# A change to a kernel

A Trainium2 kernel in Tile. Each change is traced through the code before it is run; then its result is given, and at the end why.

## The inputs

From the reference program:

~~~python
D_MODEL = 2048
BATCH = 1
SEQ = 128
DEPTH = 2
DEC_BATCH = 1
DEC_SEQ = 512
PAST_LEN = 256
GRID_W = 64
N_MIXERS = 2
N_ATTN_LAYERS = (DEPTH + 1) // 2
N_LRU_LAYERS = DEPTH // 2
HEAD_DIM = 128
N_HEADS = D_MODEL // HEAD_DIM
N_KV_HEADS = N_HEADS // 4
Q_PER_KV = N_HEADS // N_KV_HEADS
ATTN_WIDTH = N_HEADS * HEAD_DIM
KV_WIDTH = N_KV_HEADS * HEAD_DIM
AXIS_DIM = HEAD_DIM // 2
ROPE_THETA = 10000.0
Q_BLOCK = 128
LRU_WIDTH = D_MODEL
LRU_BLOCKS = 8
LRU_BLOCK_DIM = LRU_WIDTH // LRU_BLOCKS
CONV_WIDTH = 4
CONV_LEFT = (CONV_WIDTH - 1) // 2
CONV_RIGHT = CONV_WIDTH - 1 - CONV_LEFT
RG_C = 8.0
EPS = 1e-6
kernel_name = 'hybrid_dit_gqa_rglru_step'
F32 = jnp.float32
_drawn_inputs = setup_inputs
def setup_inputs(seed: int = 0) -> dict:
    key = jax.random.key(seed)
    ks = jax.random.split(key, 24)
    def nrm(k, shape, std):
        return std * jax.random.normal(k, shape, F32)
    a0 = jax.random.uniform(ks[22], (N_LRU_LAYERS, 2, LRU_WIDTH), F32, minval=0.9, maxval=0.999)
    s = a0 ** (1.0 / RG_C)
    lru_lambda = jnp.log(s) - jnp.log1p(-s)
    in_w = ATTN_WIDTH + 2 * KV_WIDTH + ATTN_WIDTH
    return {
        'x_prompt': nrm(ks[0], (BATCH, SEQ, D_MODEL), 1.0),
        'x_sample': nrm(ks[1], (DEC_BATCH, DEC_SEQ, D_MODEL), 1.0),
        'c': nrm(ks[2], (DEC_BATCH, D_MODEL), 1.0),
        'cache_k': nrm(ks[3], (DEC_BATCH, N_ATTN_LAYERS, PAST_LEN, N_KV_HEADS, HEAD_DIM), 1.0),
        'cache_v': nrm(ks[4], (DEC_BATCH, N_ATTN_LAYERS, PAST_LEN, N_KV_HEADS, HEAD_DIM), 1.0),
        'state_lru': nrm(ks[5], (DEC_BATCH, N_LRU_LAYERS, 2, LRU_WIDTH), 0.5),
        'c_ctx': nrm(ks[6], (D_MODEL,), 1.0),
        'w_mod': nrm(ks[7], (DEPTH, D_MODEL, 3 * D_MODEL), 0.5 * D_MODEL ** -0.5),
        'b_mod': nrm(ks[8], (DEPTH, 3 * D_MODEL), 0.01),
        'g_pre': 1.0 + nrm(ks[9], (DEPTH, D_MODEL), 0.05),
        'g_post': 1.0 + nrm(ks[10], (DEPTH, D_MODEL), 0.05),
        'w_in_attn': nrm(ks[11], (N_ATTN_LAYERS, D_MODEL, in_w), D_MODEL ** -0.5),
        'q_norm': 1.0 + nrm(ks[12], (N_ATTN_LAYERS, HEAD_DIM), 0.05),
        'k_norm': 1.0 + nrm(ks[13], (N_ATTN_LAYERS, HEAD_DIM), 0.05),
        'w_out_attn': nrm(ks[14], (N_ATTN_LAYERS, ATTN_WIDTH, D_MODEL), ATTN_WIDTH ** -0.5),
        'w_in_lru': nrm(ks[15], (N_LRU_LAYERS, D_MODEL, 2 * LRU_WIDTH), D_MODEL ** -0.5),
        'conv_w': nrm(ks[16], (N_LRU_LAYERS, CONV_WIDTH, LRU_WIDTH), CONV_WIDTH ** -0.5),
        'conv_b': nrm(ks[17], (N_LRU_LAYERS, LRU_WIDTH), 0.01),
        'w_rg_a': nrm(ks[18], (N_LRU_LAYERS, 2, LRU_BLOCKS, LRU_BLOCK_DIM, LRU_BLOCK_DIM), LRU_BLOCK_DIM ** -0.5),
        'b_rg_a': nrm(ks[19], (N_LRU_LAYERS, 2, LRU_WIDTH), 0.01),
        'w_rg_x': nrm(ks[20], (N_LRU_LAYERS, 2, LRU_BLOCKS, LRU_BLOCK_DIM, LRU_BLOCK_DIM), LRU_BLOCK_DIM ** -0.5),
        'b_rg_x': nrm(ks[21], (N_LRU_LAYERS, 2, LRU_WIDTH), 0.01),
        'lru_lambda': lru_lambda,
        'w_out_lru': nrm(ks[23], (N_LRU_LAYERS, LRU_WIDTH, D_MODEL), LRU_WIDTH ** -0.5),
    }
def setup_inputs(seed=0):
    import zlib
    import numpy as np
    out = dict(_drawn_inputs(seed))
    spreads = {}
    factors = {'g_post': 2.7, 'q_norm': 8.0, 'b_rg_a': 38.689, 'b_rg_x': 8.0}
    for name, (base, spread) in spreads.items():
        noise = np.random.default_rng([zlib.crc32(name.encode()), seed]).standard_normal(out[name].shape)
        drawn = base * np.exp(spread * noise) if base else spread * noise
        out[name] = __import__('jax').numpy.asarray(drawn.astype(out[name].dtype))
    for name, factor in factors.items():
        out[name] = (out[name] * factor).astype(out[name].dtype)
    return out
~~~

## The kernel

This version passes the check below.

~~~python
import math
from contextlib import ExitStack
import concourse.bass as bass
import concourse.tile as tile
from concourse import mybir
from concourse.masks import make_identity
from concourse._compat import with_exitstack
F32 = mybir.dt.float32
F32R = mybir.dt.float32r
BF16 = mybir.dt.bfloat16
AF = mybir.ActivationFunctionType
ALU = mybir.AluOpType
AX = mybir.AxisListType
PSUM = bass.MemoryType.PSUM
D = 2048
KT = 16
NL = 512
NP = 128
TW = 644
TH = TW // 2
PO = 514
TE = PO + NP
TOFF = [0, 128, 256, 384, PO]
PAIRS = [(0, 1), (2, 3), (4,)]
NH = 16
NKV = 4
HD = 128
EPS = 1e-6
QSCALE = HD ** -0.5
NORM = "dadad"
AHEAD = 3
QV = (1, 2, 3)
QO = (2, 2, 3)
PB = 4
GATE2 = (1, 2, 5)
GATE1 = (3, 4, 5, 6)
NB1 = 2
LAST = [[(0, 1)], [(2, 3), (4,)]]
@with_exitstack
def hybrid_step(ctx: ExitStack, tc: tile.TileContext, i, o):
    nc = tc.nc
    V, S, G, PE, SY = nc.vector, nc.scalar, nc.gpsimd, nc.tensor, nc.sync
    mult, add, sub = ALU.mult, ALU.add, ALU.subtract
    def pool(name, bufs, space=None, stack=None):
        kw = {} if space is None else {"space": space}
        return (stack or ctx).enter_context(
            tc.tile_pool(name=name, bufs=bufs, reuse_waits="tile", **kw))
    cst = pool("cst", 1)
    actp = pool("actp", 1)
    rawp = pool("rawp", 4)
    ring = pool("ring", 3)
    small = pool("small", 2)
    pss = ExitStack()
    ps = pool("psA", 2, PSUM, stack=pss)
    psG = pool("psG", 1, PSUM, stack=pss)
    g_s = [tc.dram_tile([128, TW], F32, name=f"g_s{h}") for h in range(NH)]
    q_s = tc.dram_tile([NL + NP, D], F32, name="q_s")
    k_s = tc.dram_tile([NL + NP, 512], F32, name="k_s")
    v_s = tc.dram_tile([NL + NP, 512], F32, name="v_s")
    x1_s = [tc.dram_tile([128, D], F32, name=f"x1_s{m}") for m in range(5)]
    y_s = [tc.dram_tile([128, TW], F32, name=f"y_s{k}") for k in range(KT)]
    def ps1():
        return ps.tile([128, 512], F32, name="p1", tag="p1")
    def psd():
        return ps.tile([128, 2, 512], F32, name="pd", tag="pd")
    hi = actp.tile([128, KT, TW], F32R, name="hi")
    lo = actp.tile([128, KT, TW], F32R, name="lo")
    for t in (hi, lo):
        for a, b in ((NL, PO), (TE, TW)):
            G.memset(t[:, :, a:b].bitcast(F32), 0.0)
    ident = cst.tile([128, 128], F32, name="ident")
    make_identity(nc, ident)
    ones = cst.tile([128, 128], F32R, name="ones")
    V.memset(ones.bitcast(F32), 1.0)
    sel = cst.tile([128, 2, 2], F32R, name="sel")
    V.memset(sel.bitcast(F32), 0.0)
    for c in range(2):
        V.memset(sel[:, c, c:c + 1].bitcast(F32), 1.0)
    sel4 = cst.tile([128, 2], F32, name="sel4")
    V.tensor_reduce(sel4, ident.rearrange("p (j q) -> p q j", q=32)[:, :2], axis=AX.X, op=add)
    def load_cols(name, parts, n_cols=128):
        rows = cst.tile([128, 128], F32, name="vr", tag="vr", bufs=2)
        r = 0
        for ap in parts:
            n = ap.shape[0]
            SY.dma_start(rows[r:r + n], ap)
            r += n
        p = ps1()
        PE.transpose(p[:, :r], rows[:r], ident[:r, :r])
        t = cst.tile([128, n_cols], F32, name=name)
        V.tensor_copy(t[:, :r], p[:, :r])
        return t
    def fold(ap):
        return ap.rearrange("(a f) -> a f", f=128)
    def fold2(ap):
        return ap.rearrange("l (a f) -> (l a) f", f=128)
    VD = load_cols("VD", [fold(i["c"][0]), fold(i["c_ctx"])], 32)
    cT = cst.tile([128, KT, 2], F32, name="cT")
    sg = small.tile([128, 32], F32, name="sg", tag="sg")
    S.activation(sg, VD, AF.Sigmoid)
    V.tensor_tensor(cT.rearrange("p k c -> p c k"), VD.rearrange("p (c k) -> p c k", c=2),
                    sg.rearrange("p (c k) -> p c k", c=2), op=mult)
    ce = cst.tile([128, 32], F32, name="ce")
    ct = cst.tile([128, 32], F32, name="ct")
    def lam_setup():
        lam = VC[:, 64:96]
        n = small.tile([128, 32], F32, name="ln", tag="l0")
        e = small.tile([128, 32], F32, name="le", tag="l1")
        w = small.tile([128, 32], F32, name="lw", tag="l2")
        p = small.tile([128, 32], F32, name="lp", tag="l3")
        V.tensor_scalar(n, lam, -1.0, None, op0=mult)
        V.tensor_tensor(n, n, lam, op=ALU.max)
        S.activation(e, n, AF.Exp, scale=-1.0)
        V.tensor_scalar(w, e, 2.0, None, op0=add)
        V.reciprocal(w, w)
        V.tensor_tensor(w, w, e, op=mult)
        V.tensor_tensor(e, w, w, op=mult)
        V.tensor_scalar(p, e, 1.0 / 19, 1.0 / 17, op0=mult, op1=add)
        for j in (15, 13, 11, 9, 7, 5, 3, 1):
            V.tensor_tensor(p, p, e, op=mult)
            V.tensor_scalar(p, p, 1.0 / j, None, op0=add)
        V.tensor_tensor(p, p, w, op=mult)
        V.tensor_scalar(n, lam, 0.0, None, op0=ALU.min)
        V.scalar_tensor_tensor(n, p, -2.0, n, op0=mult, op1=add)
        V.tensor_scalar(ce, n, 8.0, None, op0=mult)
        V.tensor_scalar(ct, n, -4.0, None, op0=mult)
    def rstd_of(ss, n, count, tag):
        v = small.tile([128, n], F32, name="rv", tag=tag + "v")
        r = small.tile([128, n], F32, name="rr", tag=tag + "r")
        a = small.tile([128, n], F32, name="ra", tag=tag + "a")
        V.tensor_scalar(v, ss, 1.0 / count, EPS, op0=mult, op1=add)
        S.activation(a, v, AF.Sqrt)
        V.reciprocal(r, a)
        V.tensor_tensor(a, v, r, op=mult)
        V.tensor_tensor(a, a, r, op=mult)
        V.tensor_scalar(a, a, -0.5, 1.5, op0=mult, op1=add)
        V.tensor_tensor(r, r, a, op=mult)
        return r
    shift = [cst.tile([128, KT, 2], F32, name=f"shift{l}") for l in range(2)]
    scale = [cst.tile([128, KT, 2], F32, name=f"scale{l}") for l in range(2)]
    def load_w(w, row0, nk, col0, n):
        raw = rawp.tile([128, 2048], F32, name="raw", tag="raw")
        rows = w[row0:row0 + nk * 128, col0:col0 + n].rearrange("(k p) n -> p k n", p=128)
        SY.dma_start(raw[:, :nk * n].rearrange("p (k n) -> p k n", k=nk), rows)
        return raw
    def split_w(src):
        n = src.shape[1]
        wh = ring.tile([128, 1024], F32R, name="wh", tag="wh")[:, :n]
        wl = ring.tile([128, 1024], F32R, name="wl", tag="wl")[:, :n]
        with tc.high_priority():
            S.copy(wh, src)
            V.tensor_tensor(wl, src, wh.bitcast(F32), op=sub)
        return wh, wl
    def mm3(out, ah, al, bh, bl, first, last):
        PE.matmul(out, ah, bh, start=first, stop=False)
        PE.matmul(out, ah, bl, start=False, stop=False)
        PE.matmul(out, al, bh, start=False, stop=last)
    def gemm_nat(w, col0, after=None, pairs=PAIRS):
        acc = [psd() for _ in pairs]
        for kb in range(4):
            raw = load_w(w, kb * 512, 4, col0, 512)
            for half in range(2):
                wh, wl = split_w(raw[:, half * 1024:half * 1024 + 1024])
                for (a, ms), k2 in [(x, y) for x in zip(acc, pairs) for y in range(2)]:
                    k = kb * 4 + half * 2 + k2
                    bh, bl = wh[:, k2 * 512:k2 * 512 + 512], wl[:, k2 * 512:k2 * 512 + 512]
                    for j, m in enumerate(ms):
                        mm3(a[:, j], hi[:, k, TOFF[m]:TOFF[m] + 128], lo[:, k, TOFF[m]:TOFF[m] + 128],
                            bh, bl, k == 0, k == KT - 1)
            if after:
                after()
        return acc
    def gemm_T_cols(outs, w, col0, t, after, first):
        for kb in range(2):
            raw = load_w(w, kb * 1024, 8, col0, 256)
            for half in range(2):
                wh, wl = split_w(raw[:, half * 1024:half * 1024 + 1024])
                for f in range(2):
                    for k4 in range(4):
                        k = kb * 8 + half * 4 + k4
                        c = slice(k4 * 256 + f * 128, k4 * 256 + f * 128 + 128)
                        PE.matmul(outs[f], wh[:, c], hi[:, k, t], start=(k == 0 and first[f]), stop=False,
                                  skip_group_check=True)
                        PE.matmul(outs[f], wh[:, c], lo[:, k, t], start=False, stop=False, skip_group_check=True)
                        PE.matmul(outs[f], wl[:, c], hi[:, k, t], start=False, stop=(k == KT - 1),
                                  skip_group_check=True)
            after()
    def gemm_T_part(acc, raw, k0):
        for half in range(2):
            wh, wl = split_w(raw[:, half * 1024:half * 1024 + 1024])
            for f in range(2):
                a = acc[f]
                for k4 in range(4):
                    k = k0 + half * 4 + k4
                    c = slice(k4 * 256 + f * 128, k4 * 256 + f * 128 + 128)
                    for h in range(2):
                        t = slice(h * TH, h * TH + TH)
                        mm3(a[:, h, :TH], wh[:, c], wl[:, c], hi[:, k, t], lo[:, k, t], k == 0, k == KT - 1)
    def gemm_T(w, col0, after=None):
        acc = [psd(), psd()]
        for kb in range(2):
            gemm_T_part(acc, load_w(w, kb * 1024, 8, col0, 256), kb * 8)
            if after:
                after()
        return acc
    w_in = i["w_in_attn"][0]
    xs = ExitStack()
    pa = pool("pa", 1, stack=xs)
    def x_rows(m):
        return i["x_sample"][0, m * 128:m * 128 + 128] if m < 4 else i["x_prompt"][0]
    xn = [pa.tile([128, D], F32, name=f"xn{m}") for m in range(5)]
    c32 = pa.tile([128, KT, 32], F32, name="c32")
    G.memset(c32, 0.0)
    G.tensor_copy(c32[:, :, :2], cT)
    vacc = [psG.tile([128, len(ms), 512], F32, name=f"pg{j}", tag=f"pg{j}") for j, ms in enumerate(PAIRS)]
    def load_x(m):
        ssx = small.tile([128, 1], F32, name="ssx", tag="ssx")
        junk = pa.tile([128, D], BF16, name="junk", tag="junk")
        S.activation(junk, xn[m], AF.Square, accum_out=ssx)
        rx = rstd_of(ssx, 1, D, "rx")
        V.tensor_scalar(xn[m], xn[m], rx, None, op0=mult)
    def gemv0(fb, kb, pm):
        raw = rawp.tile([128, 2048], F32, name="raw", tag="raw")
        r4 = raw.rearrange("p (k a n) -> p k a n", k=4, a=2)
        for a in range(2):
            SY.dma_start(r4[:, :, a], i["w_mod"][0, kb * 512:kb * 512 + 512,
                                                 a * D + fb * 256:a * D + fb * 256 + 256]
                         .rearrange("(k p) n -> p k n", p=128))
        for j in range(4):
            PE.matmul(pm[32 * j:32 * j + 32], c32[:, kb * 4 + j], raw[:, j * 512:j * 512 + 512],
                      start=(kb == 0), stop=(kb == 3))
    def row0(pm):
        row = pa.tile([128, 512], F32, name="row", tag="row", bufs=1)
        S.copy(row, pm)
        return row
    def cols0(fb, pm, row):
        pc = pm[:, :8]
        for b in range(4):
            PE.matmul(pc[:, 2 * b:2 * b + 2], row[:, b * 128:b * 128 + 128], sel4, start=True, stop=True)
        kt = fb * 2
        tmp = small.tile([128, 2, 2, 2], F32, name="mt", tag="mt")
        bm = VA[:, 32:64].rearrange("p (a k) -> p a k", a=2)[:, :, kt:kt + 2]
        V.tensor_tensor(tmp, pc.rearrange("p (a f c) -> p a f c", a=2, f=2),
                        bm.unsqueeze(3).to_broadcast([128, 2, 2, 2]), op=add)
        V.scalar_tensor_tensor(scale[0][:, kt:kt + 2], tmp[:, 1], 1.0,
                               VA[:, kt:kt + 2].unsqueeze(2).to_broadcast([128, 2, 2]), op0=add, op1=mult)
        V.tensor_copy(shift[0][:, kt:kt + 2], tmp[:, 0])
    def put(k, c, src, t):
        sc, sh = scale[0][:, k, c:c + 1], shift[0][:, k, c:c + 1]
        n = t.stop - t.start
        v = pa.tile([128, NL], F32, name="v", tag="v", bufs=2)
        S.activation(hi[:, k, t], src, AF.Identity, scale=sc, bias=sh)
        S.activation(v[:, :n], src, AF.Identity, scale=sc, bias=sh)
        V.tensor_tensor(lo[:, k, t], v[:, :n], hi[:, k, t].bitcast(F32), op=sub)
    def x_t(k):
        p = ps1()
        for m in range(4):
            PE.transpose(p[:, m * 128:m * 128 + 128], xn[m][:, k * 128:k * 128 + 128], ident)
        return p
    def load_wv(fb):
        w = pa.tile([128, 1024], F32, name="wv", tag="wv", bufs=2)
        SY.dma_start(w.rearrange("p (k n) -> p k n", k=2),
                     w_in[fb * 256:fb * 256 + 256, 2560:3072].rearrange("(k p) n -> p k n", p=128))
        return w
    def v_part(fb, k2, toks, w):
        k = fb * 2 + k2
        for m in toks:
            t = slice(TOFF[m], TOFF[m] + 128)
            b = slice(k2 * 512, k2 * 512 + 512)
            mm3(vacc[m // 2][:, m % 2], hi[:, k, t], lo[:, k, t], w[0][:, b], w[1][:, b], k == 0, k == KT - 1)
    VA = load_cols("VA", [fold2(i["g_pre"]), fold2(i["b_mod"])])
    with tc.manual_schedule():
        for m in range(5):
            SY.dma_start(xn[m], x_rows(m))
        for m in range(5):
            load_x(m)
        wv = None
        for n in range(9):
            now = n < 8
            if now:
                pm = ps.tile([128, 512], F32, name="pm", tag="pm", bufs=1)
                gemv0(n, 0, pm)
                wn = load_wv(n)
            if n:
                v_part(n - 1, 0, (0, 1), wv)
            if now:
                gemv0(n, 1, pm)
            if n:
                v_part(n - 1, 0, (2, 3), wv)
            if now:
                gemv0(n, 2, pm)
            if n:
                v_part(n - 1, 0, (4,), wv)
            if now:
                xt = [x_t(n * 2 + f) for f in range(2)]
                wn = split_w(wn)
                gemv0(n, 3, pm)
                row = row0(pm)
            if n:
                v_part(n - 1, 1, (0, 1), wv)
            if now:
                cols0(n, pm, row)
            if n:
                v_part(n - 1, 1, (2, 3, 4), wv)
            if now:
                for f in range(2):
                    put(n * 2 + f, 0, xt[f], slice(0, NL))
                p = ps1()
                for f in range(2):
                    PE.transpose(p[:, f * 128:f * 128 + 128], xn[4][:, (n * 2 + f) * 128:(n * 2 + f) * 128 + 128],
                                 ident)
                for f in range(2):
                    put(n * 2 + f, 1, p[:, f * 128:f * 128 + 128], slice(PO, TE))
                wv = wn
    VB = load_cols("VB", [fold2(i["conv_w"][0]), fold(i["conv_b"][0])], 80)
    VC = load_cols("VC", [fold2(i["b_rg_a"][0]), fold2(i["b_rg_x"][0]), fold2(i["lru_lambda"][0]),
                          fold2(i["state_lru"][0, 0])])
    xs.close()
    xs = ExitStack()
    pb = pool("pb", 1, stack=xs)
    def gemv():
        for part in range(2):
            for half in range(2):
                acc = [pb.tile([128, 1024], F32, name=f"ga{c}", tag=f"ga{c}") for c in range(2)]
                for kb in range(8):
                    w = rawp.tile([128, 2048], F32, name="raw", tag="raw")
                    w2 = w.rearrange("p (k n) -> p k n", k=2)
                    SY.dma_start(w2, i["w_mod"][1, kb * 256:kb * 256 + 256,
                                                part * D + half * 1024:part * D + half * 1024 + 1024]
                                 .rearrange("(k p) n -> p k n", p=128))
                    for k2 in range(2):
                        k = kb * 2 + k2
                        for c in range(2):
                            if k == 0:
                                V.tensor_scalar(acc[c], w2[:, k2], cT[:, k, c:c + 1], None, op0=mult)
                            else:
                                V.scalar_tensor_tensor(acc[c], w2[:, k2], cT[:, k, c:c + 1], acc[c],
                                                       op0=mult, op1=add)
                    yield
                pd_ = psd()
                for c in range(2):
                    ah, al = split_w(acc[c])
                    for j, x in enumerate((ah, al)):
                        for b in range(2):
                            PE.matmul(pd_[:2, b], sel[:, c], x[:, b * 512:b * 512 + 512], start=(c + j == 0),
                                      stop=(c + j == 2))
                row = pb.tile([2, 2, 512], F32, name="row", tag="row")
                S.copy(row, pd_[:2])
                for k in range(8):
                    PE.transpose(pd_[:, 0, 2 * k:2 * k + 2], row[:, k // 4, (k % 4) * 128:(k % 4) * 128 + 128],
                                 ident[:2, :2])
                kt = half * 8
                src = pd_[:, 0, :16].rearrange("p (k c) -> p c k", c=2)
                bcol = VA[:, 80 + part * 16 + kt:80 + part * 16 + kt + 8].unsqueeze(1).to_broadcast([128, 2, 8])
                if part == 0:
                    V.tensor_tensor(shift[1][:, kt:kt + 8].rearrange("p k c -> p c k"), src, bcol, op=add)
                else:
                    tmp = small.tile([128, 2, 8], F32, name="gt", tag="gt")
                    V.tensor_tensor(tmp, src, bcol, op=add)
                    gp = VA[:, 16 + kt:16 + kt + 8].unsqueeze(1).to_broadcast([128, 2, 8])
                    V.scalar_tensor_tensor(scale[1][:, kt:kt + 8].rearrange("p k c -> p c k"), tmp, 1.0,
                                           gp, op0=add, op1=mult)
    gv = gemv()
    credit = [0.0]
    def background():
        credit[0] += 32 / 36
        while credit[0] >= 1:
            credit[0] -= 1
            next(gv, None)
    tab = {}
    for nm in ("rope_cos", "rope_sin"):
        t = pb.tile([128, 4, 128], F32, name=nm)
        SY.dma_start(t, i[nm].rearrange("(m p) d -> p m d", p=128))
        tab[nm] = t
    gains, ropeC, ropeS = {}, {}, {}
    for nm in ("q", "k"):
        g = pb.tile([128, 128], F32, name=f"gain_{nm}")
        src = i[nm + "_norm"]
        SY.dma_start(g, src[0:1, :].to_broadcast([128, 128]))
        if nm == "q":
            V.tensor_scalar(g, g, QSCALE, None, op0=mult)
        gains[nm] = g
        C = pb.tile([128, 4, 128], F32, name=f"ropeC_{nm}")
        V.tensor_tensor(C, tab["rope_cos"], g.unsqueeze(1).to_broadcast([128, 4, 128]), op=mult)
        Sn = pb.tile([128, 4, 2, 2, 32], F32, name=f"ropeS_{nm}")
        s5 = tab["rope_sin"].rearrange("p m (a h e) -> p m a h e", a=2, h=2)
        g4 = g.rearrange("p (a h e) -> p a h e", a=2, h=2)
        for m in range(4):
            for h in range(2):
                V.tensor_tensor(Sn[:, m, :, h], s5[:, m, :, h], g4[:, :, 1 - h], op=mult)
        ropeC[nm], ropeS[nm] = C, Sn
    def norm_rope(acc, nm, dst, extra=None):
        for a, ms in zip(acc, PAIRS):
            n = len(ms)
            qf = pb.tile([128, 2, 512], F32, name="qf", tag="qf", bufs=2)
            qs = pb.tile([128, 2, 512], F32, name="qs", tag="qs", bufs=2)
            S.copy(qf[:, :n], a[:, :n])
            S.activation(qs[:, :n], a[:, :n], AF.Square)
            ss = small.tile([128, 8], F32, name="ss", tag="ss")
            nh = n * 4
            V.tensor_reduce(ss[:, :nh], qs[:, :n].rearrange("p m (h d) -> p (m h) d", d=128), axis=AX.X, op=add)
            r = rstd_of(ss[:, :nh], nh, HD, f"rq{n}")
            qv = qf[:, :n].rearrange("p m (h d) -> p (m h) d", d=128)
            V.tensor_tensor(qv, qv, r.unsqueeze(2).to_broadcast([128, nh, 128]), op=mult)
            if ms[0] < 4:
                t2 = pb.tile([128, 2, 512], F32, name="t2", tag="t2")
                for j, m in enumerate(ms):
                    q3 = qf[:, j].rearrange("p (h d) -> p h d", d=128)
                    V.tensor_tensor(qs[:, j].rearrange("p (h d) -> p h d", d=128), q3,
                                    ropeC[nm][:, m].unsqueeze(1).to_broadcast([128, 4, 128]), op=mult)
                    q5 = qf[:, j].rearrange("p (h a f e) -> p h a f e", h=4, a=2, f=2)
                    t5 = t2[:, j].rearrange("p (h a f e) -> p h a f e", h=4, a=2, f=2)
                    for f in range(2):
                        V.tensor_tensor(t5[:, :, :, f], q5[:, :, :, 1 - f],
                                        ropeS[nm][:, m, :, f].unsqueeze(1).to_broadcast([128, 4, 2, 32]), op=mult)
                V.tensor_tensor(qs, qs, t2, op=add)
            else:
                V.tensor_tensor(qs[:, 0].rearrange("p (h d) -> p h d", d=128),
                                qf[:, 0].rearrange("p (h d) -> p h d", d=128),
                                gains[nm].unsqueeze(1).to_broadcast([128, 4, 128]), op=mult)
                if extra is not None:
                    G.dma_start(extra, qs[:, 0])
            G.dma_start(dst[ms[0] * 128:ms[0] * 128 + n * 128].rearrange("(m p) n -> p m n", p=128), qs[:, :n])
    def g_evac(acc, gb):
        for f in range(2):
            th = pb.tile([128, 2, 512], F32, name="qs", tag="qs", bufs=2)
            gg = pb.tile([128, 2, 512], F32, name="qf", tag="qf", bufs=2)
            S.activation(th[:, :, :TH], acc[f][:, :, :TH], AF.Tanh, scale=0.5)
            V.scalar_tensor_tensor(gg[:, :, :TH], th[:, :, :TH], 1.0, acc[f][:, :, :TH], op0=add, op1=mult)
            G.dma_start(g_s[gb * 2 + f].rearrange("p (h t) -> p h t", h=2), gg[:, :, :TH])
    for a, ms in zip(vacc, PAIRS):
        n = len(ms)
        vf = pb.tile([128, 2, 512], F32, name="qf", tag="qf", bufs=2)
        (V.tensor_copy if ms[0] == 2 else S.copy)(vf[:, :n], a[:, :n])
        G.dma_start(v_s[ms[0] * 128:ms[0] * 128 + n * 128].rearrange("(m p) n -> p m n", p=128), vf[:, :n])
        if ms[0] == 4:
            G.dma_start(o["new_cache_v"], vf[:, 0])
    pss.close()
    ps = pool("ps", 4, PSUM, stack=pss)
    norm_rope(gemm_nat(w_in, 2048, background), "k", k_s, o["new_cache_k"])
    for n in range(4):
        norm_rope(gemm_nat(w_in, n * 512, background), "q", q_s[:, n * 512:n * 512 + 512])
    for gb in range(8):
        g_evac(gemm_T(w_in, 3072 + gb * 256, background), gb)
    for _ in gv:
        pass
    lam_setup()
    xs.close()
    pss.close()
    xs = ExitStack()
    pc_ = pool("pc", 1, stack=xs)
    psS = pool("psS", 2, PSUM, stack=xs)
    psH = pool("psH", 4, PSUM, stack=xs)
    def pst():
        return psS.tile([128, 2, 512], F32, name="sp", tag="sp")
    def psh():
        return psH.tile([128, 512], F32, name="ph", tag="ph")
    def attn_kv(j):
        c = slice(j * 128, j * 128 + 128)
        raw = rawp.tile([128, 2048], F32, name="raw", tag="raw")
        kx = raw[:, :896].rearrange("p (t d) -> p t d", d=128)
        vx = pc_.tile([128, 7, 128], F32, name="vx", tag="vx")
        for x, cache, scr in ((kx, "cache_k", k_s), (vx, "cache_v", v_s)):
            SY.dma_start(x[:, 0:2], i[cache][0, 0, :, j, :].rearrange("(t p) d -> p t d", p=128))
            SY.dma_start(x[:, 2:7], scr[:, c].rearrange("(t p) d -> p t d", p=128))
        kh = pc_.tile([128, 896], F32R, name="kh", tag="kh", bufs=2)
        kl = pc_.tile([128, 896], F32R, name="kl", tag="kl", bufs=2)
        for a, e in ((0, 4), (4, 7)):
            p = psh()
            n = (e - a) * 128
            for t in range(a, e):
                PE.transpose(p[:, (t - a) * 128:(t - a) * 128 + 128], kx[:, t], ident)
            d = slice(a * 128, e * 128)
            S.copy(kh[:, d], p[:, :n])
            V.tensor_tensor(kl[:, d], p[:, :n], kh[:, d].bitcast(F32), op=sub)
        return kh, kl, vx
    def attn_v(j):
        kh, kl, vx = kvs[j]
        vh = pc_.tile([128, 7, 128], F32R, name="vh", tag="vh")
        vl = pc_.tile([128, 7, 128], F32R, name="vl", tag="vl")
        S.copy(vh, vx)
        G.tensor_tensor(vl, vx, vh.bitcast(F32), op=sub)
        vs[j] = (vh, vl)
    def attn_q(h):
        raw = rawp.tile([128, 2048], F32, name="raw", tag="raw")
        qx = raw[:, :640].rearrange("p (t d) -> p t d", t=5)
        SY.dma_start(qx, q_s[:, h * 128:h * 128 + 128].rearrange("(t p) d -> p t d", p=128))
        gt = raw[:, 640:640 + TW]
        SY.dma_start(gt, g_s[h])
        qh = ring.tile([128, 1024], F32R, name="wh", tag="wh")
        ql = ring.tile([128, 1024], F32R, name="wl", tag="wl")
        qs_[h] = qh, ql, gt, raw[:, 640 + TW:640 + TW + 512], qx
    def attn_qt(h, a, e):
        qh, ql, _, _, qx = qs_[h]
        p = psh()
        for m in range(a, e):
            PE.transpose(p[:, (m - a) * 128:(m - a) * 128 + 128], qx[:, m], ident)
        d = slice(a * 128, e * 128)
        n = (e - a) * 128
        S.copy(qh[:, d], p[:, :n])
        V.tensor_tensor(ql[:, d], p[:, :n], qh[:, d].bitcast(F32), op=sub)
    def softmax(sv, n, P, eng):
        mx = small.tile([128, 2], F32, name="mx", tag="mx", bufs=4)
        sm = small.tile([128, 2], F32, name="sm", tag="sm", bufs=4)
        rs = small.tile([128, 2], F32, name="rs", tag="rs", bufs=4)
        V.tensor_reduce(mx[:, :n], sv, axis=AX.XY if n == 1 else AX.X, op=ALU.max, negate=True)
        for j in range(n):
            src, dst = (sv, P) if n == 1 else (sv[:, j], P[:, j])
            S.activation(dst, src, AF.Exp, bias=mx[:, j:j + 1], accum_out=sm[:, j:j + 1])
        V.reciprocal(rs[:, :n], sm[:, :n])
        for j in range(n):
            dst = P if n == 1 else P[:, j]
            if eng == "a":
                S.activation(dst, dst, AF.Copy, scale=rs[:, j:j + 1])
            elif eng == "p":
                G.tensor_scalar(dst, dst, rs[:, j:j + 1], None, op0=mult)
            else:
                V.tensor_scalar(dst, dst, rs[:, j:j + 1], None, op0=mult)
    kvs, vs, qs_, live = {}, {}, {}, {}
    def stage_s(it):
        h, m = it
        j = h // 4
        kh, kl = kvs[j][:2]
        qh, ql = qs_[h][:2]
        sp = pst()
        P = pc_.tile([128, 2, 384], F32, name="P", tag="P", bufs=PB)
        live[it] = P
        if m < 4:
            t = slice(m * 128, m * 128 + 128)
            for b in range(2):
                ks = slice(b * 384, b * 384 + 384)
                mm3(sp[:, b, :384], qh[:, t], ql[:, t], kh[:, ks], kl[:, ks], True, True)
            softmax(sp[:, :, :384], 1, P, NORM[m])
        else:
            for e in range(2):
                qh, ql = qs_[h - 1 + e][:2]
                mm3(sp[:, e, :128], qh[:, 512:640], ql[:, 512:640], kh[:, 768:896], kl[:, 768:896], True, True)
            softmax(sp[:, :, :128], 2, P[:, :, :128], NORM[4])
    pts = {}
    def stage_t(it):
        h, m = it
        P = live.pop(it)
        if m in (0, 2, 4):
            pts["h"] = pc_.tile([128, 6, 256], F32R, name="pth", tag="pth", bufs=2)
            pts["l"] = pc_.tile([128, 6, 256], F32R, name="ptl", tag="ptl", bufs=2)
        pth, ptl = pts["h"], pts["l"]
        if m < 4:
            qc = slice((m % 2) * 128, (m % 2) * 128 + 128)
            for b in range(2):
                pt = psh()
                for c in range(3):
                    PE.transpose(pt[:, c * 128:c * 128 + 128], P[:, b, c * 128:c * 128 + 128], ident)
                src = pt[:, :384].rearrange("p (c q) -> p c q", q=128)
                dh, dl = pth[:, b * 3:b * 3 + 3, qc], ptl[:, b * 3:b * 3 + 3, qc]
                S.copy(dh, src)
                V.tensor_tensor(dl, src, dh.bitcast(F32), op=sub)
        else:
            pt = psh()
            for e in range(2):
                PE.transpose(pt[:, e * 128:e * 128 + 128], P[:, e, :128], ident)
            S.copy(pth[:, 0], pt[:, :256])
            V.tensor_tensor(ptl[:, 0], pt[:, :256], pth[:, 0].bitcast(F32), op=sub)
        return pth, ptl
    pos = {}
    def stage_v(it, pth, ptl):
        h, m = it
        vh, vl = vs[h // 4]
        if m in (0, 2):
            return
        if m in (1, 4):
            pos[h] = psh()
        po = pos[h]
        if m < 4:
            c = (m // 2) * 256
            for kt in range(6):
                mm3(po[:, c:c + 256], vh[:, kt], vl[:, kt], pth[:, kt], ptl[:, kt], kt == 0, kt == 5)
        else:
            mm3(po[:, :256], vh[:, 6], vl[:, 6], pth[:, 0], ptl[:, 0], True, True)
        if m < 3:
            return
        yv = qs_[h][3]
        if m == 3:
            V.scalar_tensor_tensor(yv, po, 0.5, qs_[h][2][:, :512], op0=mult, op1=mult)
            S.copy(hi[:, h, :512], yv)
            G.tensor_tensor(lo[:, h, :512], yv, hi[:, h, :512].bitcast(F32), op=sub)
        else:
            h0 = h - 1
            for e in range(2):
                V.scalar_tensor_tensor(yv[:, e * 128:e * 128 + 128], po[:, e * 128:e * 128 + 128], 0.5,
                                       qs_[h0 + e][2][:, PO:TE], op0=mult, op1=mult)
            y2 = yv[:, :256].rearrange("p (h t) -> p h t", h=2)
            S.copy(hi[:, h0:h0 + 2, PO:TE], y2)
            V.tensor_tensor(lo[:, h0:h0 + 2, PO:TE], y2, hi[:, h0:h0 + 2, PO:TE].bitcast(F32), op=sub)
    items = []
    for h in range(NH):
        items += [(h, m) for m in range(4)]
        if h % 2:
            items.append((h, 4))
    done = {}
    kvs[0] = attn_kv(0)
    attn_q(0)
    attn_qt(0, 0, 4)
    attn_qt(0, 4, 5)
    def step_s(n):
        if n < len(items):
            stage_s(items[n])
    def step_t(n):
        if 0 <= n - AHEAD < len(items):
            done[n - AHEAD] = stage_t(items[n - AHEAD])
    def step_v(n):
        a = n - AHEAD - 1
        if 0 <= a < len(items):
            h, m = items[a]
            if m == 0 and h % 4 == 0:
                attn_v(h // 4)
            stage_v((h, m), *done.pop(a))
    def step_q(n):
        if n >= len(items):
            return
        h, m = items[n]
        nxt = h + 1
        if nxt < NH:
            if m == 3 and h % 4 == 3:
                kvs[nxt // 4] = attn_kv(nxt // 4)
            q0, q1, q2 = QO if h % 2 else QV
            if m == q0:
                attn_q(nxt)
            if m == q1:
                attn_qt(nxt, 0, 4)
            if m == q2:
                attn_qt(nxt, 4, 5)
    for n in range(len(items) + AHEAD + 1):
        for f in (step_s, step_t, step_v, step_q):
            f(n)
    xs.close()
    ps = pool("ps2", 4, PSUM)
    gpool = pool("gpool", 1)
    def gate_cols(l, ps_, Gs):
        for n in range(4):
            c0 = 2 * D + n * 512
            acc = gpool.tile([128, 2, 512], F32, name="ga", tag="ga")
            gp = gpool.tile([128, 512], F32, name="gp", tag="gp")
            SY.dma_start(gp, i["g_post"][l:l + 1, n * 512:n * 512 + 512].to_broadcast([128, 512]))
            G.memset(acc, 0.0)
            for c in range(2):
                SY.dma_start(acc[0:1, c], i["b_mod"][l:l + 1, c0:c0 + 512])
            for kb in range(4):
                raw = load_w(i["w_mod"][l], kb * 512, 4, c0, 512)
                for k4 in range(4):
                    for c in range(2):
                        V.scalar_tensor_tensor(acc[:, c], raw[:, k4 * 512:k4 * 512 + 512],
                                               cT[:, kb * 4 + k4, c:c + 1], acc[:, c], op0=mult, op1=add)
                yield
            Gc = ps_[0].tile([128, 2, 512], F32, name="Gc", tag="Gc", bufs=2)
            pg = psd()
            ah, al = split_w(acc.rearrange("p c n -> p (c n)"))
            for c in range(2):
                PE.matmul(pg[:, c], ones, ah[:, c * 512:c * 512 + 512], start=True, stop=False)
                PE.matmul(pg[:, c], ones, al[:, c * 512:c * 512 + 512], start=False, stop=True)
            V.tensor_tensor(Gc, pg, gp.unsqueeze(1).to_broadcast([128, 2, 512]), op=mult)
            Gs.append(Gc)
    def drain(g):
        for _ in g:
            pass
    def out_proj(w, p, gc, Gs, finish, late=None, double=()):
        oG = p.tile([128, 5, D], F32, name="oG")
        ss = p.tile([128, 5, 4], F32, name="sso")
        rest = iter(())
        kb = [0]
        def after():
            kb[0] += 1
            for _ in range(2 if kb[0] in double else 1):
                next(gc, None)
            next(rest, None)
            if late:
                late(kb[0])
        for n in range(4):
            cs = slice(n * 512, n * 512 + 512)
            for grp in ([PAIRS] if n < 3 else LAST):
                acc = gemm_nat(w, n * 512, after, pairs=grp)
                drain(rest)
                Gc = Gs[n]
                for a, ms in zip(acc, grp):
                    k, c = len(ms), ms[0] // 4
                    V.tensor_tensor(oG[:, ms[0]:ms[0] + k, cs], a[:, :k],
                                    Gc[:, c].unsqueeze(1).to_broadcast([128, k, 512]), op=mult)
                    for j, m in enumerate(ms):
                        S.activation(a[:, j], a[:, j], AF.Square, accum_out=ss[:, m, n:n + 1])
                if n == 3:
                    rest = finish(grp, oG, ss)
        return rest
    def post_rstd(ms, ss):
        k = len(ms)
        st = small.tile([128, 2], F32, name="sst", tag="sst")
        V.tensor_reduce(st[:, :k], ss[:, ms[0]:ms[0] + k], axis=AX.X, op=add)
        return rstd_of(st[:, :k], k, D, f"ro{k}")
    def x1_tile(m, oG, r, j, src):
        raw = rawp.tile([128, 2048], F32, name="raw", tag="raw")
        SY.dma_start(raw, src)
        V.scalar_tensor_tensor(raw, oG[:, m], r[:, j:j + 1], raw, op0=mult, op1=add)
        return raw
    xs = ExitStack()
    pd = pool("pd", 1, stack=xs)
    def finish0(grp, oG, ss):
        rs = [post_rstd(ms, ss) for ms in grp]
        for ms, r in zip(grp, rs):
            for j, m in enumerate(ms):
                xt = x1_tile(m, oG, r, j, x_rows(m))
                G.dma_start(x1_s[m], xt)
                sx = small.tile([128, 1], F32, name="sx", tag="sx")
                S.activation(oG[:, m], xt, AF.Square, accum_out=sx)
                r1 = rstd_of(sx, 1, D, "r1")
                V.tensor_scalar(oG[:, m], xt, r1, None, op0=mult)
                if m:
                    yield
        for ms in grp:
            n, c, t0 = len(ms), ms[0] // 4, TOFF[ms[0]]
            nk = 8 // n
            t = slice(t0, t0 + n * 128)
            for kb in range(KT // nk):
                p = psd()
                pv = p.rearrange("p b n -> p (b n)").rearrange("p (k j t) -> p k j t", k=nk, j=n)
                for k in range(nk):
                    kk = kb * nk + k
                    for j, m in enumerate(ms):
                        PE.transpose(pv[:, k, j], oG[:, m, kk * 128:kk * 128 + 128], ident)
                v = pd.tile([128, 8, 128], F32, name="v", tag="v", bufs=2)
                vv = v.rearrange("p (k j) t -> p k j t", k=nk)
                for k in range(nk):
                    kk = kb * nk + k
                    sc, sh = scale[1][:, kk, c:c + 1], shift[1][:, kk, c:c + 1]
                    if k * n * 2 >= 8:
                        S.activation(vv[:, k], pv[:, k], AF.Identity, scale=sc, bias=sh)
                    else:
                        V.tensor_scalar(vv[:, k], pv[:, k], sc, sh, op0=mult, op1=add)
                ks = slice(kb * nk, kb * nk + nk)
                v3 = v.rearrange("p (k j) t -> p k (j t)", k=nk)
                S.copy(hi[:, ks, t], v3)
                V.tensor_tensor(lo[:, ks, t], v3, hi[:, ks, t].bitcast(F32), op=sub)
                if kb % 2:
                    yield
    gates = [], []
    gc0 = gate_cols(0, [pd], gates[0])
    rest = out_proj(i["w_out_attn"][0], pd, gc0, gates[0], finish0, double=GATE2)
    w_l = i["w_in_lru"][0]
    p0s = []
    for blk in range(NB1):
        p0 = psd()
        p0s.append(p0)
        for e in range(2):
            gemm_T_cols([p0[:, e, 0:256], p0[:, e, 256:512]], w_l, e * D + blk * 256, slice(0, 256),
                        lambda: next(rest, None), (True, False))
    drain(rest)
    xs.close()
    xs = ExitStack()
    pe = pool("pe", 1, stack=xs)
    st = cst.tile([128, 2, KT], F32, name="st")
    def pad():
        xp = pe.tile([128, TW + 4], F32, name="xp", tag="xp")
        G.memset(xp[:, 0:1], 0.0)
        G.memset(xp[:, TW + 1:], 0.0)
        return xp
    def conv(xp, kt):
        xc = pe.tile([128, TW], F32, name="xc", tag="xc", bufs=3)
        V.tensor_scalar(xc, xp[:, 0:TW], VB[:, kt:kt + 1], VB[:, 64 + kt:65 + kt], op0=mult, op1=add)
        for j in range(1, 4):
            V.scalar_tensor_tensor(xc, xp[:, j:j + TW], VB[:, j * 16 + kt:j * 16 + kt + 1], xc,
                                   op0=mult, op1=add)
        xh = pe.tile([128, TW], F32R, name="xh", tag="xh", bufs=2)
        xl = pe.tile([128, TW], F32R, name="xl", tag="xl", bufs=2)
        S.copy(xh, xc)
        V.tensor_tensor(xl, xc, xh.bitcast(F32), op=sub)
        return xc, xh, xl
    pfs = []
    gc1 = gate_cols(1, pfs, gates[1])
    for blk in range(8):
        if blk in GATE1:
            next(gc1)
        xcs, gbs = [], []
        if blk < NB1:
            p0 = p0s[blk]
            t2 = slice(256, TW)
            n2 = TW - 256
            px, pg = psd(), psd()
            gemm_T_cols([px[:, 0, :n2], px[:, 1, :n2]], w_l, blk * 256, t2, lambda: None, (True, True))
            for f in range(2):
                xp = pad()
                S.copy(xp[:, 1:257], p0[:, 0, f * 256:f * 256 + 256])
                S.copy(xp[:, 257:TW + 1], px[:, f, :n2])
                xcs.append(conv(xp, blk * 2 + f))
            gemm_T_cols([pg[:, 0, :n2], pg[:, 1, :n2]], w_l, D + blk * 256, t2, lambda: None, (True, True))
            for f in range(2):
                g = pe.tile([128, TW], F32, name="gb", tag="gb", bufs=3)
                for dst, src in ((g[:, :256], p0[:, 1, f * 256:f * 256 + 256]), (g[:, 256:], pg[:, f, :n2])):
                    S.activation(dst, src, AF.Tanh, scale=0.5)
                    V.scalar_tensor_tensor(dst, dst, 1.0, src, op0=add, op1=mult)
                gbs.append(g)
        else:
            acc = gemm_T(w_l, blk * 256)
            for f in range(2):
                xp = pad()
                S.copy(xp[:, 1:TW + 1].rearrange("p (h t) -> p h t", h=2), acc[f][:, :, :TH])
                xcs.append(conv(xp, blk * 2 + f))
            acc = gemm_T(w_l, D + blk * 256)
            for f in range(2):
                g = pe.tile([128, TW], F32, name="gb", tag="gb", bufs=3)
                g2 = g.rearrange("p (h t) -> p h t", h=2)
                S.activation(g2, acc[f][:, :, :TH], AF.Tanh, scale=0.5)
                V.scalar_tensor_tensor(g2, g2, 1.0, acc[f][:, :, :TH], op0=add, op1=mult)
                gbs.append(g)
        raw = rawp.tile([128, 2048], F32, name="raw", tag="raw")
        r4 = raw.rearrange("p (g d k n) -> p g d k n", g=2, d=2, k=2)
        for g, nm in enumerate(("w_rg_a", "w_rg_x")):
            for d in range(2):
                SY.dma_start(r4[:, g, d], i[nm][0, d, blk].rearrange("(k p) n -> p k n", p=128))
        wg = [split_w(raw[:, g * 1024:g * 1024 + 1024]) for g in range(2)]
        for f in range(2):
            ft = blk * 2 + f
            gt = [pe.tile([128, 2, TW], F32, name=n_, tag=n_, bufs=b_)
                  for n_, b_ in (("R", 2), ("I", 2))]
            for d in range(2):
                for g in range(2):
                    a = psd()
                    wh, wl = wg[g]
                    for k in range(2):
                        c0 = (d * 2 + k) * 256 + f * 128
                        for h in range(2):
                            t = slice(h * TH, h * TH + TH)
                            mm3(a[:, h, :TH], wh[:, c0:c0 + 128], wl[:, c0:c0 + 128],
                                xcs[k][1][:, t], xcs[k][2][:, t], k == 0, k == 1)
                    bc = 32 * g + d * 16 + ft
                    S.activation(gt[g][:, d].rearrange("p (h t) -> p h t", h=2), a[:, :, :TH], AF.Sigmoid,
                                 bias=VC[:, bc:bc + 1])
            R, I = gt
            T = pe.tile([128, 2, TW], F32, name="T", tag="T", bufs=1)
            for d in range(2):
                S.activation(T[:, d], R[:, d], AF.Tanh, scale=ct[:, d * 16 + ft:d * 16 + ft + 1])
            for d in range(2):
                S.activation(R[:, d], R[:, d], AF.Exp, scale=ce[:, d * 16 + ft:d * 16 + ft + 1])
            V.scalar_tensor_tensor(T, R, 1.0, T, op0=add, op1=mult)
            V.tensor_scalar(R, T, -1.0, 1.0, op0=mult, op1=add)
            G.memset(R[:, :, NL:PO], 0.0)
            V.scalar_tensor_tensor(T, T, -2.0, T, op0=add, op1=mult)
            S.activation(T, T, AF.Sqrt, scale=-1.0)
            V.tensor_tensor(I, I, xcs[f][0].unsqueeze(1).to_broadcast([128, 2, TW]), op=mult)
            V.tensor_tensor(I, I, T, op=mult)
            G.memset(I[:, :, NL:PO], 0.0)
            G.tensor_copy(I[:, 1, NL:NL + 1], VC[:, 96 + 16 + ft:97 + 16 + ft])
            V.tensor_tensor_scan(T[:, 0, :TE], R[:, 0, :TE], I[:, 0, :TE], VC[:, 96 + ft:97 + ft], op0=mult, op1=add)
            V.tensor_tensor_scan(T[:, 1, :TE][:, ::-1], R[:, 1, :TE][:, ::-1], I[:, 1, :TE][:, ::-1], 0.0,
                                 op0=mult, op1=add)
            G.tensor_copy(st[:, 0, ft:ft + 1], T[:, 0, TE - 1:TE])
            G.tensor_copy(st[:, 1, ft:ft + 1], T[:, 1, PO:PO + 1])
            V.tensor_tensor(R[:, 0, :TE], T[:, 0, :TE], T[:, 1, :TE], op=add)
            V.scalar_tensor_tensor(R[:, 0, :TE], R[:, 0, :TE], 0.5, gbs[f][:, :TE], op0=mult, op1=mult)
            G.dma_start(y_s[ft][:, :TE], R[:, 0, :TE])
    xs.close()
    def final_state():
        p = psd()
        PE.transpose(p[:32, 0, :128], st.rearrange("p d k -> p (d k)"), ident)
        row = small.tile([32, 128], F32, name="grow", tag="grow")
        S.copy(row, p[:32, 0, :128])
        G.dma_start(o["new_state_lru"], row)
    def load_y(k):
        raw = rawp.tile([128, 2048], F32, name="raw", tag="raw")
        for e in range(2):
            r = raw[:, e * TE:e * TE + TE]
            SY.dma_start(r, y_s[k + e][:, :TE])
            S.copy(hi[:, k + e, :TE], r)
            V.tensor_tensor(lo[:, k + e, :TE], r, hi[:, k + e, :TE].bitcast(F32), op=sub)
    for k in range(0, KT - 2, 2):
        load_y(k)
    pf = pool("pf", 1)
    pfs.append(pf)
    def finish1(grp, oG, ss):
        rs = [post_rstd(ms, ss) for ms in grp]
        for ms, r in zip(grp, rs):
            for j, m in enumerate(ms):
                raw = rawp.tile([128, 2048], F32, name="raw", tag="raw")
                SY.dma_start(raw, x1_s[m])
                dst = o["y_sample"][m * 128:m * 128 + 128] if m < 4 else o["y_prompt"]
                nh = 2 if m >= 2 else 1
                for h in range(nh):
                    c = slice(h * D // nh, (h + 1) * D // nh)
                    V.scalar_tensor_tensor(raw[:, c], oG[:, m, c], r[:, j:j + 1], raw[:, c], op0=mult, op1=add)
                    (SY if m >= 2 else G).dma_start(dst[:, c], raw[:, c])
        yield
    def late(kb):
        if kb == 2:
            load_y(KT - 2)
        if kb == 4:
            final_state()
    drain(out_proj(i["w_out_lru"][0], pf, gc1, gates[1], finish1, late))
_INS = ["x_prompt", "x_sample", "c", "cache_k", "cache_v", "state_lru", "c_ctx", "w_mod", "b_mod", "g_pre",
        "g_post", "w_in_attn", "q_norm", "k_norm", "w_out_attn", "w_in_lru", "conv_w", "conv_b", "w_rg_a",
        "b_rg_a", "w_rg_x", "b_rg_x", "lru_lambda", "w_out_lru"]
_OUTS = {"y_prompt": (NP, D), "y_sample": (NL, D), "new_cache_k": (NP, 512), "new_cache_v": (NP, 512),
         "new_state_lru": (32, 128)}
def _rope_tables():
    import numpy as np
    n = np.arange(NL)
    inv = (np.float32(10000.0) ** (-np.arange(0, 64, 2, dtype=np.float32) / np.float32(64))).astype(np.float32)
    ar = (n // 64).astype(np.float32)[:, None] * inv
    ac = (n % 64).astype(np.float32)[:, None] * inv
    ang = np.concatenate([ar, ar, ac, ac], axis=-1).astype(np.float32)
    sin = np.sin(ang)
    sin[:, 0:32] *= -1
    sin[:, 64:96] *= -1
    return np.cos(ang).astype(np.float32), sin.astype(np.float32)
def kernel(**inputs):
    import numpy as np
    import concourse.bacc as bacc
    from concourse.bass_utils import run_bass_kernel_spmd
    nc = bacc.Bacc("TRN2", target_bir_lowering=False, num_devices=1)
    arrays = {n: np.ascontiguousarray(inputs[n]) for n in _INS}
    arrays["rope_cos"], arrays["rope_sin"] = _rope_tables()
    ins = {n: nc.dram_tensor(n, a.shape, mybir.dt.from_np(a.dtype), kind="ExternalInput").ap()
           for n, a in arrays.items()}
    outs = {n: nc.dram_tensor(n, s, F32, kind="ExternalOutput").ap() for n, s in _OUTS.items()}
    with tile.TileContext(nc) as tc:
        hybrid_step(tc, ins, outs)
    r = run_bass_kernel_spmd(nc, [arrays], core_ids=[0]).results[0]
    return (r["y_prompt"].reshape(1, NP, D), r["y_sample"].reshape(1, NL, D),
            r["new_cache_k"].reshape(1, 1, NP, NKV, HD), r["new_cache_v"].reshape(1, 1, NP, NKV, HD),
            r["new_state_lru"].reshape(1, 1, 2, D))
~~~

## The check

Each version is built for the chip and then run in the instruction-level simulator with its race detector on. The run must end, and the outputs must be finite and agree with the reference within bounds. A version can fail by a data race, a semaphore race, a deadlock, NaN or inf, wrong values, a read of memory that it has not written, or a refusal by the build. The simulator fills memory that was never written with NaN and refuses most reads of bytes that still belong to an earlier tile. Tile gives a tile its slot at its first write; tiles of one tag take their slots in the order in which the code first writes them, while other ready work may be reordered; a deadlock over slots is found when the kernel is built.

## Change 1, to the kernel above

~~~diff
--- before.py
+++ after.py
@@ -423,11 +423,10 @@
             G.dma_start(dst[ms[0] * 128:ms[0] * 128 + n * 128].rearrange("(m p) n -> p m n", p=128), qs[:, :n])
     def g_evac(acc, gb):
         for f in range(2):
-            th = pb.tile([128, 2, 512], F32, name="qs", tag="qs", bufs=2)
-            gg = pb.tile([128, 2, 512], F32, name="qf", tag="qf", bufs=2)
-            S.activation(th[:, :, :TH], acc[f][:, :, :TH], AF.Tanh, scale=0.5)
-            V.scalar_tensor_tensor(gg[:, :, :TH], th[:, :, :TH], 1.0, acc[f][:, :, :TH], op0=add, op1=mult)
-            G.dma_start(g_s[gb * 2 + f].rearrange("p (h t) -> p h t", h=2), gg[:, :, :TH])
+            gg = rawp.tile([128, 2048], F32, name="raw", tag="raw")[:, :TW].rearrange("p (h t) -> p h t", h=2)
+            S.activation(gg, acc[f][:, :, :TH], AF.Tanh, scale=0.5)
+            V.scalar_tensor_tensor(gg, gg, 1.0, acc[f][:, :, :TH], op0=add, op1=mult)
+            G.dma_start(g_s[gb * 2 + f].rearrange("p (h t) -> p h t", h=2), gg)
     for a, ms in zip(vacc, PAIRS):
         n = len(ms)
         vf = pb.tile([128, 2, 512], F32, name="qf", tag="qf", bufs=2)
@@ -459,7 +458,7 @@
         c = slice(j * 128, j * 128 + 128)
         raw = rawp.tile([128, 2048], F32, name="raw", tag="raw")
         kx = raw[:, :896].rearrange("p (t d) -> p t d", d=128)
-        vx = pc_.tile([128, 7, 128], F32, name="vx", tag="vx")
+        vx = raw[:, 896:1792].rearrange("p (t d) -> p t d", d=128)
         for x, cache, scr in ((kx, "cache_k", k_s), (vx, "cache_v", v_s)):
             SY.dma_start(x[:, 0:2], i[cache][0, 0, :, j, :].rearrange("(t p) d -> p t d", p=128))
             SY.dma_start(x[:, 2:7], scr[:, c].rearrange("(t p) d -> p t d", p=128))
~~~

### Trace

1. Hunks in order.
   - `g_evac`: the pb tiles `qs` and `qf` give way to one rawp tile, tag "raw" (4 slots of 8 KiB), viewed as [128, 2, 322]. Tanh, the multiply and the store all use it in place.
   - `attn_kv`: `vx` leaves its own pc tag and becomes columns 896:1792 of the raw tile that already holds `kx` in 0:896.

2. `g_evac`, shapes and operands. `[:, :TW]` gives 644 columns, and h=2 by t=322 equals TH. `S.activation(gg, acc[f][:, :, :TH], AF.Tanh...)` reads PSUM and writes SBUF. The V op then reads `gg` and one PSUM tensor and writes `gg` element over element. It takes one PSUM input, so it is legal. The write of all 644 columns precedes the store, and g_s gets all 644. Tile orders S, V and the DMA through the tile.

3. Can the `g_evac` raws block the stream? For gb=0, gemm_T makes a load raw, a background raw (most calls), a second load raw, and perhaps another background raw. Then come two `gg` raws, then the next gb. Each load raw is freed by `split_w`, and each background raw by V ops with `acc[c]`. Neither needs a later raw. A `gg` waits for acc, whose matmuls need only earlier raws, and is freed by its store. Every release depends on earlier work, so this costs overlap only. The middle and last gb behave the same way.

4. `attn_kv`, space and contents. 1792 columns fit in 2048. `vx` [128,7,128] receives 0:2 and 2:7, so all 7 blocks are written before `S.copy(vh, vx)`. G reads SBUF only. The pc pool shrinks. The contents are sound.

5. Lifetime of the kv raw. It used to end at the `kx` transposes in `attn_kv`. It now ends at `S.copy(vh, vx)` and `G.tensor_tensor(vl, vx, ...)` in `attn_v`, called in `step_v` for item (4j, 0), with `a = n - AHEAD - 1 = n - 4`. Items: h=0 is 0..3; h=1 is 4..8; h=2 is 9..12; h=3 is 13..17, (3,4) being 17; h=4 starts at 18.

6. First trips. kv0 and q0 are taken before the loop. q1 comes at n=1 (QV, m=1) and q2 at n=6 (item (1,2), QO), which makes four slots. q3 comes at n=10 (item (2,1)). kv0 was released by `attn_v(0)` at n=4, so q3 gets that slot. q0 and q1 last until `stage_v` of (1,4), item 8, at n=12, because it reads `qs_[h0 + e][2]` and writes `yv`. No cycle here.

7. Group change. q4 is requested at n=15 (item (3,2)) and kv1 at n=16 (item (3,3)); they take the slots of q0 and q1. Held now: q2, q3, q4, kv1. q5 is requested at n=19 (item (4,1)) by `attn_q(5)`. In the old code kv1 was free once its transposes at n=16 ran. Which slot is free now?
   - q2 and q3: released by `stage_v((3,4))`, a=17, at n=21.
   - q4: needed until (5,4), later still.
   - kv1: released by `attn_v(1)`, a=18, at n=22.

8. Can the scheduler run the n=21 work ahead of q5, since other ready work may move? At n=20, item (4,2) calls `attn_qt(5, 0, 4)`, whose `p = psh()` is first written by a transpose of q5's `qx`. That transpose needs q5's DMA, hence q5's slot. `stage_v((3,4))` does `pos[h] = psh()` at n=21, same tag "ph". Tiles of one tag are first written in code order, so this `po` cannot be written before the n=20 `p`. The release of q2 and q3 therefore waits on q5, and q5 waits on that release.

9. Does kv1 offer an exit through `attn_v(1)`? It writes `vh` and `vl`, each with a single slot in pc. The slots hold group 0's values, read by `mm3(po[:, :256], vh[:, 6], ...)` of (3,4). That is the same blocked work from step 8. So kv1 is stuck behind the same cycle, and all four raw slots are closed.

10. Could q5's request be served earlier by another order? kv1 precedes q5 in tag "raw", and q4 precedes kv1; q0 and q1 yield exactly the two slots those use. Five raws must overlap in four slots under any ordering.

11. Remaining places. kl/kh have two slots and are unchanged. Later load raws in `gate_cols` and the LRU part are untouched. `kx` and `vx` share a tile in disjoint columns, so no read meets foreign bytes.

12. Weighing. The `g_evac` hunk holds up. The `vx` hunk stretches kv1's raw past q5's request, and the cycle q5 raw → "ph" tile at n=20 → `po` of (3,4) → release of q2/q3 (and of `vh`, thus kv1) → q5 raw closes on every schedule. The forecast is a slot deadlock found when the kernel is built.

Verdict before the run: it deadlocks (chance of passing: 4 in 100).

### Result

The version deadlocked.

~~~text
DeadlockException: Deadlock detected!
Tile raw_5848 (needed by I-5849, InstDMACopy from kernel.py::486) is waiting for a slot of tag 'raw' (without tag= or offset=, a tile's tag is its name) of pool 'rawp' (bufs=4); all of that tag's slots are held by raw_5290, raw_5460, raw_5658, raw_5720.
Tile vh_5971 (needed by I-5973, InstTensorCopy from kernel.py::480) is waiting for a slot of tag 'vh' (without tag= or offset=, a tile's tag is its name) of pool 'pc' (bufs=1); all of that tag's slots are held by vh_5211.
If the tiles on a line above must be live at the same time, raise bufs= for their tag or give some of them another tag.
  line 919, in kernel: with tile.TileContext(nc) as tc:
~~~

## Trying a fix

Steps 7 to 9 found this: `raw_5848` is q5's raw, its four holders q2, q3, q4 and kv1; `vh_5971` is group 1's `vh`, `vh_5211` group 0's. A repair must request q5 after (3,4) releases q2 and q3; extra `vh`/`vl` slots would cost more space.

~~~diff
--- before.py
+++ after.py
@@ -622,5 +622,5 @@
             if m == 3 and h % 4 == 3:
                 kvs[nxt // 4] = attn_kv(nxt // 4)
-            q0, q1, q2 = QO if h % 2 else QV
+            q0, q1, q2 = QO if h % 2 else QV if h % 4 else (3, 3, 3)
             if m == q0:
                 attn_q(nxt)
~~~

At n=21 `step_v` finishes (3,4) before `step_q` requests q5, so only q4 and kv1 remain held. All q5 transposes still precede (5,0) at n=22, where `attn_v(1)` also frees kv1. The changes at h=8 and h=12 repeat this pattern, and q1 merely moves to n=3. No tile or byte is added. The remaining risk is a fault hidden in the `g_evac` reuse, whose raws appear to depend only on earlier work. Chance of passing: 91 in 100.

The patched version passed the check.

The run confirms that requesting head 5's raw at n=21 removes the deadlock; the patched version was not run on a chip. The patch cures the fault and gives up early loads and transposes for heads 1, 5, 9 and 13; head 1 did not need it. "A repair must request q5 after (3,4)" is too strong: a separate `vx` tile for later groups would free kv1 early.

## Why change 1 failed

The deciding rule is the check's: tiles of one tag are first written in code order, here in tag "raw" with its four slots and in tag "ph", where head 5's transposes come before the `po` of (3,4). Before the change, the pc tile `vx` protected these lines, since a kv group's raw went free after its `kx` transposes and was open to the next head. Group 0 may share its raw safely, because `attn_v(0)` at n=4 frees it before head 3's raw at n=10.

On a chip. The build stops while the instructions are being ordered, so no program exists and nothing reaches a chip.

The trace in hindsight. The forecast was right. Steps 7 to 9 decided it, and their counts hold. The result settles step 9: the `vh` line shows that no exit ran through `attn_v(1)`. Step 10's "under any ordering" holds only for the requests as the failing code places them: in the patched version head 5's request comes after the release of heads 2 and 3. That version keeps the `g_evac` hunk, which supports step 3, though no run tested the hunk alone.

To carry over. When a tile is folded into a rotating tag's tile, find the new last reader and count the live tiles of that tag at each later request. Then check whether the release waits on that same request, through data or through another tag's slots or first-write order; repeat this for later groups, since group 0 alone was harmless here.
